# Adaptive-norm attention and convolution block with a product-key expert layer

A Trainium2 kernel in raw Bass, and a series of changes to it. Each change is traced through the code, then its result is given.

The kernel drives five engine queues by hand and orders them with counting semaphores. In a first pass over the NK = 128 expert chunks, the tensor engine multiplies each chunk with tokens HALF to T - 1 in banks 6 and 7 alternately, the scalar engine applies Gelu, and the results are spilled to `gelu_dram`. A second pass repeats the product and the Gelu for tokens 0 to HALF - 1: `make_prod` multiplies the Gelu by dense gates, and `v_tile` accumulates the products with the value chunks in banks 0 to 3. Beside it, the GPSIMD engine gathers value rows and coefficients for the other tokens, and the vector engine sums them in `acc`, signalling each row with `row_added`. At the end `acc` is transposed into banks 4 to 7, both halves are added to `xt`, and the sync engine stores the eight blocks.

## The inputs

The reference program's inputs, by name, type and shape:

~~~text
x: float32 [1, 512, 1024]
c: float32 [1, 1024]
w_ada: float32 [1, 1024, 6144]
b_ada: float32 [1, 6144]
norm1_g: float32 [1, 1024]
w_in: float32 [1, 1024, 3080]
b_fgate: float32 [1, 8]
conv_w: float32 [1, 3, 512]
q_norm_g: float32 [1, 64]
k_norm_g: float32 [1, 64]
w_out: float32 [1, 1024, 1024]
norm2_g: float32 [1, 1024]
w_peer_q: float32 [1, 1024, 2048]
sub_keys_1: float32 [1, 128, 128]
sub_keys_2: float32 [1, 128, 128]
expert_u: float32 [1, 16384, 1024]
expert_v: float32 [1, 16384, 1024]
~~~

## The kernel

This version passes the check below. Parts that the changes do not touch are left out, as marked.

~~~python
from contextlib import ExitStack
import concourse.bass as bass
from concourse import mybir
F32 = mybir.dt.float32
F32R = mybir.dt.float32r
BF16 = mybir.dt.bfloat16
U32 = mybir.dt.uint32
ALU = mybir.AluOpType
ACT = mybir.ActivationFunctionType
AX = mybir.AxisListType
P = 128
D = 1024
T = 512
DK = D // P
TT = T // P
HEADS = 8
HD = 64
CT = 4
TOPK = 16
NK = 128
PH = 8
EPS = 1e-6
LOWEST = -3.0e38
MASKED = -1.0e30
RING = 4
LINE = 1024
AREA = 107 * 1024 + 256
C_V, C_Q, C_CONV, C_OUT, C_PEER, C_U, C_E = 0, 4, 12, 24, 32, 48, 176
ADA = 48
LATE_PARTS = (2, 4, 5, 3)
HEAD_TILES = (2, 2, 4, 2, 2, 4, 2, 2)
OUT_TILES = (2, 2, 2, 2, 2, 1, 1, 0)
ADA_RING = 2
ADA_SUMMED = (7, 8)
TOK_GROUP = 8
TOK_BLOCK = 32
GROUP = 4
HALF = T // 2
PAIR = TT // 2
ROWS = 10
COEFS = 4
COEF_RING = 8
BEHIND = 5
POOL_LO = 2
PAIRED = 2
U_A2, U_T, U_B, U_C = 31, 33, 36, 100
BODY_CHUNKS = 16
BODY_GROUPS = 8
GROUPS = HALF // TOK_GROUP
BLOCKS = HALF // TOK_BLOCK
TAKE_GROUPS = 8
SCORE_RING = 3
DECAY_RING = 4
SM_C, SM_BADA, SM_G1, SM_G2, SM_CW, SM_GQ, SM_GK, SM_BF = 0, 8, 56, 64, 72, 84, 85, 86
SM_N = SM_BF + 1
def build(nc, x_t, small, w_fg, sub_keys, w_ada, w_front, out_t):
    gelu_dram = nc.dram_tensor("gelu_spill", (NK, P, HALF), F32).ap()
    decay_dram = nc.dram_tensor("decay_rows", (HEADS, T), F32).ap()
    gate_dram = nc.dram_tensor("gate_spill", (NK // GROUP, P, BLOCKS, GROUP * TOK_BLOCK), F32).ap()
    with ExitStack() as ctx:
        def sb(name, shape, dt):
            return ctx.enter_context(nc.sbuf_tensor(name, shape, dt))
        def sem(name):
            return ctx.enter_context(nc.semaphore(name))
# ... lines 65 to 89 left out
        def at(name, kib, shape, dt):
            n = 4 if dt != BF16 else 2
            for d in shape[1:]:
                n *= d
            assert area + kib * 1024 + n <= area + AREA, (name, area, kib, n)
            return nc.alloc_sbuf_tensor_at(name, shape, dt, offset=int(area + kib * 1024))
# ... lines 96 to 155 left out
        prod = at("prod", 4, [P, RING, HALF], F32)
        value = at("value", 22, [P, PAIRED, D], F32)
        rows = [at(f"rows{m}", (14, 18, 30, 34, 38, 42, 46, 50, 54, 58)[m], [P, D], F32) for m in range(ROWS)]
        acc = at("acc", 86, [P, PAIR, D], F32)
        coef = at("coef", 94, [P, PAIR, P], F32)
        gate_of = at("gate_of", 95, [P, PAIR, P], F32)
        expert = at("expert", 102, [P, 3, HALF], F32)
        row_at = at("row_at", 105, [P, HALF], U32)
        coef_at = at("coef_at", 106, [P, HALF], U32)
        token = sb("token", [P, PAIR], F32)
        zero = sb("zero", [P, 1], F32)
        ps = ctx.enter_context(nc.psum_tensor("ps", [P, 8, 512], F32))
        second_v = ps[:, 4, 0:PH * TOPK].rearrange("p (h b) -> p h b", b=TOPK)
        index_of = ps[:, 4, PH * TOPK:3 * PH * TOPK].rearrange("p (k a h) -> p k a h", k=2, h=PH)
        tok = ps[:, 5, 0:4 * TAKE_GROUPS * TOK_GROUP].rearrange("p (m n) -> p m n", m=4)
        raw_loaded = [sem(f"raw_loaded{s}") for s in range(RING)]
        hi_ready = sem("hi_ready")
        lo_ready = sem("lo_ready")
        chunk_used = sem("chunk_used")
        small_in = sem("small_in")
        x_in = sem("x_in")
        wfg_in = sem("wfg_in")
        keys_in = sem("keys_in")
        consts = sem("consts")
        exp_c = sem("exp_c")
        silu_ready = sem("silu_ready")
        ada1_in = [sem(f"ada1_in{k}") for k in range(2 * DK)]
        ada1_summed = sem("ada1_summed")
        ada1_done = sem("ada1_done")
        ada2_in = [sem(f"ada2_in{k}") for k in range(ADA_RING)]
        ada2_used = sem("ada2_used")
# ... lines 187 to 237 left out
        gate_exp = sem("gate_exp")
        gates_ready = sem("gates_ready")
        slots_done = sem("slots_done")
        slots_taken = sem("slots_taken")
        gate_hi_ready = sem("gate_hi_ready")
        gelu_done = sem("gelu_done")
        gelu_stored = [sem(f"gelu_stored{s}") for s in range(RING)]
        onehot_ready = sem("onehot_ready")
        scat_done = sem("scat_done")
        scat_hi_taken = sem("scat_hi_taken")
        scat_added = sem("scat_added")
        gate_stored = [sem(f"gate_stored{b}") for b in range(2)]
        gate_in = [sem(f"gate_in{b}") for b in range(2)]
        values_loaded = [sem(f"values_loaded{s}") for s in range(RING)]
        values_ready = sem("values_ready")
        values_used = sem("values_used")
        zero_ready = sem("zero_ready")
        prod_ready = sem("prod_ready")
        token_ready = sem("token_ready")
        places_ready = sem("places_ready")
        row_in = [sem(f"row_in{s}") for s in range(ROWS)]
        coef_in = [sem(f"coef_in{b}") for b in range(COEF_RING)]
        u_lo_ready = sem("u_lo_ready")
        row_added = sem("row_added")
        out_done = sem("out_done")
        out_ready = sem("out_ready")
        stored = sem("stored")
        QK_BANKS = (0, 1, 2, 7)
        def sh(part, k):
            return mod[:, part * DK + k:part * DK + k + 1]
        before, twice = 2, (2, 5)
        def step_chunks(h):
            first = before + h + sum(h > k for k in twice)
            return [first] + ([first + 1] if h in twice else [])
        def chunks_to_take(h):
            return [before - 1] if h == 0 else step_chunks(h - 1)
        def head_tiles(h):
            return range(sum(HEAD_TILES[:h]), sum(HEAD_TILES[:h + 1]))
        def out_tiles(j):
            first = sum(HEAD_TILES) + sum(OUT_TILES[:j])
            return range(first, first + OUT_TILES[j])
        def lo_parts(n, k):
            if n == 0 and k < DK // 2:
                return alo_first_ready, k + 1
            return alo_ready, n * DK + k + 1 - DK // 2
        def conv_bank(n):
            return (6, 5)[n] if n < before else n % 2
        def conv_taken(n):
            return ((cgate_ready, z_ready, yconv_ready)[n % 3], n // 3 + 1)
        def groups_after(m):
            return range(m * BODY_GROUPS // BODY_CHUNKS, (m + 1) * BODY_GROUPS // BODY_CHUNKS)
        def group_gates(s, half):
            t0 = s % GROUP * TOK_GROUP + half * 4
            return gblock[:, s // GROUP % 2, :].rearrange("p (i t) -> p i t", t=TOK_BLOCK)[:, :, t0:t0 + 4]
        def group_sums(part, half):
            both = ps[:, 2 * half:2 * half + 2, :].rearrange("p b (t n) -> p (b t) n", n=2 * NK)
            return both[:, :, part * NK:(part + 1) * NK].rearrange("p t n -> p n t")
        block = ctx.enter_context(nc.Block())
        @block.sync
        def _(sp):
            def load(c, slot, lo_before):
                if lo_before is not None:
                    sp.wait_ge(lo_ready, lo_before)
                sp.dma_start(raw[:, slot, :], w_front[c]).then_inc(raw_loaded[slot], 16)
            def load_again(e, s):
                if isinstance(e, int) and e < POOL_LO + RING:
                    sp.wait_ge(lo_ready, C_E + e - RING + 1)
                else:
                    sp.wait_ge(u_lo_ready, e - (POOL_LO + RING - 1))
                sp.dma_start(raw[:, s % RING, :], w_front[C_U + e]).then_inc(raw_loaded[s % RING], 16)
            def values_load(e, s):
                if not isinstance(e, int) or e >= RING:
                    sp.wait_ge(values_ready, e - (RING - 1))
                sp.dma_start(values_in[:, s % RING, :], w_front[C_E + e]).then_inc(values_loaded[s % RING], 16)
            def load_front(c):
                load(c, c % RING, c - RING + 1 if c >= RING else None)
            sp.dma_start(sm[:, :], small).then_inc(small_in, 16)
            sp.dma_start(xt[:, :, :], x_t).then_inc(x_in, 16)
            def ada_rows(k, part):
                return w_ada[k * P:(k + 1) * P, part * D:(part + 1) * D]
            for half in range(2):
                for k in range(DK):
                    rows = w_ada[k * P:(k + 1) * P, 0:2 * D].rearrange("p (s c) -> p s c", s=2)
                    sp.dma_start(ada1[:, half * DK + k, :].rearrange("p (s c) -> p s c", s=2),
                                 rows[:, :, half * D // 2:(half + 1) * D // 2]).then_inc(ada1_in[half * DK + k], 16)
                    if half and k == DK // 2:
                        load_front(2)
                if half == 0:
                    load_front(0)
# ... lines 327 to 331 left out
            def decay_load(h):
                d = h % DECAY_RING
                if h >= DECAY_RING:
                    sp.wait_ge(logits_taken, 4 * (h - DECAY_RING + 1))
                sp.dma_start(decay[:, d, :], decay_dram[h:h + 1, :].to_broadcast([P, T])).then_inc(decay_in[d], 16)
# ... lines 337 to 345 left out
            def ada_load(a):
                if a >= ADA_RING:
                    sp.wait_ge(ada2_used, a - ADA_RING + 1)
                sp.dma_start(ada2[:, a % ADA_RING, :], ada_rows(a % DK, LATE_PARTS[a // DK]))\
                  .then_inc(ada2_in[a % ADA_RING], 16)
# ... lines 351 to 364 left out
            for c in range(C_OUT + RING + DK, C_U + 7):
                load_front(c)
            def u_step(e, q, s, again=None):
                if again is None:
                    load(C_U + 7 + e, (s + 3) % RING, C_U + 4 + e)
                elif again < 6:
                    load_again(again, again)
                sp.wait_ge(gelu_done, e + 3)
                sp.dma_start(gelu_dram[e], gout[:, s, :]).then_inc(gelu_stored[s], 16)
            def gate_store(b, buf):
                sp.wait_ge(scat_added, 8 * b + 10)
                sp.dma_start(gate_dram.rearrange("g p b n -> b p g n")[b],
                             gblock[:, buf, :].rearrange("p (g n) -> p g n", n=GROUP * TOK_BLOCK))\
                  .then_inc(gate_stored[buf], 16)
# ... lines 379 to 387 left out
            def gate_load(g, buf):
                sp.dma_start(gates[:, buf, :, :], gate_dram[g]).then_inc(gate_in[buf], 16)
            for e in range(U_C, NK):
                u_step(e, e // RING, e % RING, again=e - (NK - 7) if e >= NK - 7 else None)
                if e == U_C + 10:
# ... lines 393 to 396 left out
                    for f in range(RING):
                        values_load(f, f)
            def v_step(e, s, chunk=True, values=True, group=None):
                if chunk:
                    load_again(e + 6, s + 6)
                if values:
                    values_load(e + 4, s + 4)
                if group is not None:
                    sp.wait_ge(prod_ready, e + 1)
                    gate_load(group, s // GROUP % 2)
            def group_after(g8, s):
                return g8 * 2 + (s // GROUP + 2) if s % GROUP == GROUP - 1 else None
            for e in range(8):
                v_step(e, e, group=group_after(0, e))
            with sp.Fori(1, NK // 8 - 1) as i:
                for s in range(8):
                    v_step(i * 8 + s, s, group=group_after(i, s))
            for e in range(NK - 8, NK):
                v_step(e, e % 8, chunk=e + 6 < NK, values=e + 4 < NK)
            for j in range(DK):
                sp.wait_ge(out_ready, 2 * (j + 1))
                sp.dma_start(out_t[j * P:(j + 1) * P, :], xt[:, j, :]).then_inc(stored, 16)
            sp.wait_ge(stored, 16 * DK)
        @block.gpsimd
        def _(pool):
            g = nc.gpsimd
            g.memset(ones[:, :], 1.0).then_inc(consts, 1)
            g.memset(ident[:, :], 0.0).then_inc(consts, 1)
            g.memset(identb[:, :], 0.0).then_inc(consts, 1)
            g.memset(head_ones[:, :], 0.0).then_inc(consts, 1)
            g.memset(maskb[:, :], 0.0).then_inc(consts, 1)
            g.memset(zbuf[:, 0:2], 0.0).then_inc(consts, 1)
            g.iota(iota_key[:, :], [[1, NK]], base=0, channel_multiplier=0,
                   allow_small_or_imprecise_dtypes=True).then_inc(consts, 1)
            g.iota(iota_slot[:, :], [[1, TOPK]], base=0, channel_multiplier=0,
                   allow_small_or_imprecise_dtypes=True).then_inc(consts, 1)
            pool.wait_ge(consts, 8)
            g.affine_select(out=ident[:, :], in_=ident[:, :], compare_op=ALU.not_equal, fill=1.0, base=0,
# ... lines 435 to 443 left out
            def lo_part(c, s):
                pool.wait_ge(hi_ready, c + 1)
                g.tensor_tensor(wlo[:, s, :], raw[:, s, :], whi[:, s, :].bitcast(F32), ALU.subtract)\
                 .then_inc(lo_ready, 1)
            pool.wait_ge(consts, 13)
            g.iota(token[:, :], [[P, PAIR]], base=0, channel_multiplier=1,
                   allow_small_or_imprecise_dtypes=True).then_inc(token_ready, 1)
            pool.wait_ge(token_ready, 1)
            for c in range(RING):
# ... lines 453 to 461 left out
            pool.wait_ge(ahi_ready, DK // 2)
            pool.wait_ge(lo_ready, 2 * RING)
            for h in range(HEADS):
                other = slice((1 - h % 2) * HD, (2 - h % 2) * HD)
# ... lines 466 to 472 left out
            def fetch_row(m):
                n, t, slot = m // PAIR, m % PAIR, m % ROWS
                if m >= ROWS:
                    pool.wait_ge(row_added, m - ROWS + 1)
                g.indirect_dma_start(rows[slot][:, :], None, w_front.rearrange("c p n -> (c p) n"),
                                     bass.IndirectOffsetOnAxis(row_at[:, t * P + n:t * P + n + 1], 0))\
                 .then_inc(row_in[slot], 16)
            def fetch_coef(m):
                n, t = m // PAIR, m % PAIR
                g.indirect_dma_start(coef[:, t, n:n + 1], None,
                                     gelu_dram.rearrange("e p (t o) -> (e p t) o", o=1),
                                     bass.IndirectOffsetOnAxis(coef_at[:, t * P + n:t * P + n + 1], 0))\
                 .then_inc(coef_in[n // COEFS % COEF_RING], 16)
# ... lines 486 to 501 left out
        def _(act):
            a = nc.scalar
            def split(c, slot, loads, used):
                act.wait_ge(raw_loaded[slot], 16 * loads)
                if used is not None:
                    act.wait_ge(chunk_used, used)
                a.activation(whi[:, slot, :], raw[:, slot, :], ACT.Copy).then_inc(hi_ready, 1)
            def split_front(c):
                split(c, c % RING, c // RING + 1, c - RING + 1 if c >= RING else None)
# ... lines 511 to 518 left out
            def square(out, k):
                a.activation(out, xt[:, k, :], ACT.Square).then_inc(sq_ready, 1)
            def norm_root(n, out, bank):
                act.wait_ge(ss_ready, n + 1)
                a.activation(out, ps[:, bank, :], ACT.Sqrt, bias=eps[:, :], scale=1.0 / D).then_inc(std_ready, 1)
# ... lines 524 to 561 left out
            def head_root(i):
                act.wait_ge(qss_ready, i + 1)
                if i >= 2:
                    act.wait_ge(qk_ready, i - 1)
                a.activation(std[:, i % 2, :], ps[:, 3 + i % 2, :], ACT.Sqrt, bias=eps[:, :], scale=1.0 / HD)\
                 .then_inc(qstd_ready, 1)
# ... lines 568 to 628 left out
            def scores_take(c):
                act.wait_ge(scores_done, c + 1)
                if c >= SCORE_RING:
                    act.wait_ge(scores_ranked, c - SCORE_RING + 1)
                a.activation(scores[:, c % SCORE_RING, :], ps[:, 2 + c % 2, :], ACT.Copy).then_inc(scores_taken, 1)
# ... lines 634 to 642 left out
            def u_step(e, q, s):
                split(None, (s + 3) % RING, q + (C_U // RING + 1 + (s >= 1)), e + C_U)
                act.wait_ge(chunk_used, e + (C_U + 1))
                act.wait_ge(gelu_stored[s], 16 * (q + 1))
                a.activation(gout[:, s, :], ps[:, 6 + s % 2, 0:HALF], ACT.Gelu).then_inc(gelu_done, 1)
            with act.Fori(0, U_A2 // RING) as i:
                for s in range(RING):
                    u_step(i * RING + s, i, s)
            def weights_exp(pair):
                act.wait_ge(topk_done, pair + 1)
                some = slice(pair * HALF, (pair + 1) * HALF)
                a.activation(picked[:, 2, some], picked[:, 2, some], ACT.Exp).then_inc(gate_exp, 1)
            for e in range(U_A2 // RING * RING, U_B):
                u_step(e, e // RING, e % RING)
                if e == U_A2:
                    weights_exp(0)
                if e == U_T + 1:
                    act.wait_ge(slots_done, 1)
                    a.activation(gate_hi[:, :], ps[:, 2, 0:HALF], ACT.Copy).then_inc(gate_hi_ready, 1)
            def take_scatter(g, s):
                for half in range(2):
                    act.wait_ge(scat_done, g * 2 + (half + 5))
                    a.activation(group_gates(s, half), group_sums(0, half), ACT.Copy).then_inc(scat_hi_taken, 1)
# ... lines 666 to 675 left out
            def again_split(e, q, s):
                act.wait_ge(raw_loaded[s], 16 * (q + (C_E // RING + 1)))
                if isinstance(e, int) and e < PAIRED:
                    act.wait_ge(chunk_used, C_E + e - RING + 1)
                else:
                    act.wait_ge(chunk_used, e + (C_E - PAIRED + 1))
                a.activation(whi[:, s % PAIRED, :], raw[:, s, :], ACT.Copy).then_inc(hi_ready, 1)
            def value_take(e, q, s):
                act.wait_ge(values_loaded[s], 16 * (q + 1))
                if not isinstance(e, int) or e >= PAIRED:
                    act.wait_ge(values_used, e - (PAIRED - 1))
                a.activation(value[:, s % PAIRED, :], values_in[:, s, :], ACT.Copy).then_inc(values_ready, 1)
            def u_last(e):
                act.wait_ge(chunk_used, e + (C_U + 1))
                act.wait_ge(gelu_stored[e % RING], 16 * (e // RING + 1))
                a.activation(gout[:, e % RING, :], ps[:, 6 + e % 2, 0:HALF], ACT.Gelu).then_inc(gelu_done, 1)
            def v_step(e, q, s, chunk=True, take=True):
                act.wait_ge(chunk_used, e + (C_E + 1))
                if not isinstance(e, int) or e >= RING:
                    act.wait_ge(prod_ready, e - (RING - 1))
                else:
                    act.wait_ge(gelu_stored[s], 16 * (NK // RING + 1))
                a.activation(gout[:, s, :], ps[:, 6 + s % 2, 0:HALF], ACT.Gelu).then_inc(gelu_done, 1)
                if chunk:
                    again_split(e + PAIRED, q + (s + PAIRED) // RING, (s + PAIRED) % RING)
                if take:
                    value_take(e + 1, q + (s + 1) // RING, (s + 1) % RING)
            u_step(NK - RING, NK // RING - 1, 0)
            for e in range(NK - RING + 1, NK):
                if e < NK - 1:
                    again_split(e - (NK - RING + 1), 0, e - (NK - RING + 1))
                u_last(e)
            value_take(0, 0, 0)
            for e in range(RING):
                v_step(e, 0, e)
                if e == 1:
                    weights_exp(1)
            with act.Fori(1, NK // RING - 1) as i:
# ... lines 714 to 718 left out
        def _(dve):
# ... lines 720 to 727 left out
            dve.drain()
            v.tensor_tensor(silu[:, 0, :], sm[:, SM_C:SM_C + DK], silu[:, 2, :], ALU.mult).then_inc(silu_ready, 1)
            def add_square(k):
                dve.wait_ge(sq_ready, DK + k + 1)
                if k == 0:
                    v.tensor_copy(sqsum[:, :], sq2[:, 0, :]).then_inc(sq_added, 1)
                else:
                    dve.drain()
                    v.tensor_tensor(sqsum[:, :], sqsum[:, :], sq2[:, k % 2, :], ALU.add).then_inc(sq_added, 1)
            def norm_reciprocal(n):
                dve.wait_ge(std_ready, n + 1)
                v.reciprocal((rstd, rstd2)[n][:, :], (std[:, 0, :], std2[:, :])[n])
            def make_hraw(n, k):
                if n == 0 and 2 <= k < DK // 2 + 2:
                    dve.wait_ge(ahi_ready, k - 1)
                elif k >= 2:
                    dve.wait_ge(*lo_parts(n, k - 2))
                v.scalar_tensor_tensor((hraw, hraw2)[n][:, k % 2, :], xt[:, k, :], gs[:, n, k:k + 1],
                                       (rstd, rstd2)[n][:, :],
                                       ALU.mult, ALU.mult).then_inc(hraw_ready, 1)
            def make_alo(n, k, part):
                dve.wait_ge(ahi_ready, n * DK + k + 1)
                v.scalar_tensor_tensor(alo[:, k, :], (hraw, hraw2)[n][:, k % 2, :], sh(part, k),
                                       ahi[:, k, :].bitcast(F32),
                                       ALU.add, ALU.subtract).then_inc(alo_ready, 1)
            def modulated(n, part, first, beyond):
                for k in range(first, beyond + 1):
                    if k < beyond:
                        make_hraw(n, k)
                    if k > first and (n, k - 1) >= (0, DK // 2):
                        make_alo(n, k - 1, part)
            def ada_term(total, k, tile, ready):
                if k == 0:
                    ins = v.tensor_scalar(total, tile, silu[:, 0, 0:1], None, ALU.mult)
                else:
                    ins = v.scalar_tensor_tensor(total, tile, silu[:, 0, k:k + 1], total, ALU.mult, ALU.add)
                if ready is not None:
                    ins.then_inc(ready, 1)
            def take_mod(n, done, bank=7):
                first = LATE_PARTS[n] * DK
                dve.wait_ge(adasum_done, done)
                v.tensor_tensor(mod[:, first:first + DK], ps[:, bank, first:first + DK],
                                sm[:, SM_BADA + first:SM_BADA + first + DK], ALU.add).then_inc(mod_ready, 1)
            def first_ada(half, k):
                dve.wait_ge(ada1_in[half * DK + k], 16)
                dve.drain()
                ada_term(adasum1[:, half, :, :].rearrange("p s c -> p (s c)"), k, ada1[:, half * DK + k, :],
                         ada1_summed if k == ADA_SUMMED[half] - 1 else None)
            def first_mod(half):
                def columns(x):
                    return x.rearrange("p (s k) -> p s k", s=2)[:, :, half * DK // 2:(half + 1) * DK // 2]
                dve.wait_ge(ada1_done, half + 1)
                v.tensor_tensor(columns(mod[:, 0:2 * DK]), columns(ps[:, 7, 0:2 * DK]),
                                columns(sm[:, SM_BADA:SM_BADA + 2 * DK]), ALU.add).then_inc(mod_ready, 1)
                dve.drain()
                k0 = half * DK // 2
                v.scalar_tensor_tensor(gs[:, 0, k0:k0 + DK // 2], mod[:, DK + k0:DK + k0 + DK // 2], 1.0,
                                       sm[:, SM_G1 + k0:SM_G1 + k0 + DK // 2], ALU.add, ALU.mult)
                dve.drain()
# ... lines 787 to 812 left out
            def head_squares_lo(i):
                if i >= 2:
                    dve.wait_ge(qss_ready, i - 1)
                dve.wait_ge(qsq_hi_ready, i + 1)
                v.tensor_tensor(qsq_lo[:, i % 2, :], sq[:, i % 2, :], qsq_hi[:, i % 2, :].bitcast(F32), ALU.subtract)\
                 .then_inc(qsq_lo_ready, 1)
            def head_normed(i):
# ... lines 820 to 823 left out
                if i >= CT:
                    v.scalar_tensor_tensor(kn[:, i % CT, :], ps[:, QK_BANKS[i % 4], :], sm[:, SM_GK:SM_GK + 1], rstd[:, :],
                                           ALU.mult, ALU.mult).then_inc(qk_ready, 1)
                    return
                for b in range(2):
# ... lines 829 to 853 left out
            def conv_lo(n):
                i = n // 3
                if n % 3 == 2:
                    dve.wait_ge(yconv_hi, i + 1)
                    v.tensor_tensor(ylo[:, i, :], yconv[:, :], yhi[:, i, :].bitcast(F32), ALU.subtract)\
                     .then_inc(yconv_lo, 1)
            def ada_late(tiles):
                for a in tiles:
                    if a % DK == 0 and DK <= a < 3 * DK:
                        dve.wait_ge(adasum_done, a // DK)
                    dve.wait_ge(ada2_in[a % ADA_RING], 16 * (a // ADA_RING + 1))
                    dve.drain()
                    ada_term((adasum2 if a < 3 * DK else adasum3)[:, :], a % DK, ada2[:, a % ADA_RING, :], ada2_used)
            def heads_lo(pair):
                k = CT + pair
                dve.wait_ge(att_hi, pair + 1)
                v.tensor_tensor(ylo[:, k, :], ps[:, 6, :], yhi[:, k, :].bitcast(F32), ALU.subtract)\
                 .then_inc(att_lo, 1)
# ... lines 872 to 1003 left out
            for k in range(2):
                v.tensor_copy(slots[:, k, :], ps[:, k, 0:HALF]).then_inc(slots_taken, 1)
            dve.wait_ge(gate_hi_ready, 1)
            v.tensor_tensor(gate_lo[:, :], ps[:, 2, 0:HALF], gate_hi[:, :].bitcast(F32), ALU.subtract)\
# ... lines 1008 to 1010 left out
            def take_tokens(i):
                dve.drain()
                for k in range(2):
                    v.tensor_copy(tok[:, k, :], slots[:, k, bass.ts(i, taken)])
                v.tensor_copy(tok[:, 2, :], gate_hi[:, bass.ts(i, taken)].bitcast(F32))
                v.tensor_copy(tok[:, 3, :], gate_lo[:, bass.ts(i, taken)].bitcast(F32))
                dve.drain()
            def make_onehots(g, s):
# ... lines 1019 to 1027 left out
                v.tensor_tensor(o[:, :, NK:2 * NK], same, hi, ALU.mult)
                v.tensor_tensor(o[:, :, 2 * NK:3 * NK], same, lo, ALU.mult).then_inc(onehot_ready, 1)
            def add_lo(g, s):
                for half in range(2):
                    dve.wait_ge(scat_hi_taken, g * 2 + (half + 1))
                    v.tensor_tensor(group_gates(s, half), group_gates(s, half), group_sums(1, half), ALU.add)\
                     .then_inc(scat_added, 1)
            def scatter_steps(i, final=False):
                for s in range(TAKE_GROUPS):
                    if s + 1 < TAKE_GROUPS:
                        make_onehots(i * TAKE_GROUPS + (s + 1), s + 1)
                    elif not final:
                        take_tokens(i + 1)
                        make_onehots(i * TAKE_GROUPS + TAKE_GROUPS, 0)
                    add_lo(i * TAKE_GROUPS + s, s)
# ... lines 1043 to 1062 left out
            def make_prod(e):
                g, s = e // GROUP, e % GROUP
                dve.wait_ge(gelu_done, NK + 3 + e)
                if s == 0:
                    dve.wait_ge(gate_in[g % 2], 16 * (g // 2 + 1))
                if e >= PAIRED:
                    dve.wait_ge(values_used, e - PAIRED + 1)
                v.tensor_tensor(prod[:, e % PAIRED, :].rearrange("p (b t) -> p b t", t=TOK_BLOCK),
                                gout[:, e % RING, :].rearrange("p (b t) -> p b t", t=TOK_BLOCK),
                                gates[:, g % 2, :, s * TOK_BLOCK:(s + 1) * TOK_BLOCK], ALU.mult).then_inc(prod_ready, 1)
            def again_lo(e):
                dve.wait_ge(hi_ready, C_E + e + 1)
                v.tensor_tensor(wlo[:, e % PAIRED, :], raw[:, e % RING, :], whi[:, e % PAIRED, :].bitcast(F32),
                                ALU.subtract).then_inc(u_lo_ready, 1)
            def scale_coefs(b):
                dve.wait_ge(coef_in[b % COEF_RING], 16 * PAIR * COEFS * (b // COEF_RING + 1))
                some = slice(b * COEFS, (b + 1) * COEFS)
                v.tensor_tensor(coef[:, :, some], coef[:, :, some], gate_of[:, :, some], ALU.mult)
                dve.drain()
            def add_rows(n):
                if n % COEFS == 0:
                    scale_coefs(n // COEFS)
                for t in range(PAIR):
                    m = n * PAIR + t
                    dve.wait_ge(row_in[m % ROWS], 16 * (m // ROWS + 1))
                    row, factor = rows[m % ROWS][:, :], coef[:, t, n:n + 1]
                    if n == 0:
                        v.tensor_scalar(acc[:, t, :], row, factor, None, ALU.mult).then_inc(row_added, 1)
                    else:
                        v.scalar_tensor_tensor(acc[:, t, :], row, factor, acc[:, t, :], ALU.mult, ALU.add)\
                         .then_inc(row_added, 1)
            def rows_done(e):
                return max(0, e - BEHIND) * NK // (NK - BEHIND)
            for e in range(NK):
                make_prod(e)
                if e + PAIRED < NK:
                    again_lo(e + PAIRED)
                if e == 3:
                    weights_normed(1)
                    dve.drain()
                    v.tensor_copy(gate_of[:, :, :].rearrange("p t n -> p (t n)"), fetched[2])
                    dve.drain()
                for n in range(rows_done(e), rows_done(e + 1)):
                    dve.drain()
                    add_rows(n)
            for j in range(DK):
                dve.wait_ge(out_done, j // 2 + 1)
                for f in range(2):
                    total = ps[:, 4 * f + j // 2, j % 2 * HALF:(j % 2 + 1) * HALF]
                    x_j = xt[:, j, f * HALF:(f + 1) * HALF]
                    v.scalar_tensor_tensor(x_j, total, sh(5, j), x_j, ALU.mult, ALU.add).then_inc(out_ready, 1)
        @block.tensor
        def _(pe):
            mm = nc.tensor.matmul
            pe.sem_inc(scat_done, 4)
            def column(k):
                return slice(k * P, (k + 1) * P)
            def product(out, pairs):
                for n, ((shi, slo), (mhi, mlo)) in enumerate(pairs):
                    mm(out, shi, mhi, start=n == 0, stop=False)
                    mm(out, shi, mlo, start=False, stop=False)
                    last = mm(out, slo, mhi, start=False, stop=n == len(pairs) - 1)
                return last
            def weights(slot, k):
                return whi[:, slot, column(k)], wlo[:, slot, column(k)]
            def project(c, out, hi, lo):
                pe.wait_ge(lo_ready, c + 1)
                product(out, [(weights(c % RING, k), (hi[:, k, :], lo[:, k, :])) for k in range(DK)])\
                    .then_inc(chunk_used, 1)
            def project_as_ready(chunks, outs, hi, lo, waits):
                for n, (k, hi_wait, lo_wait) in enumerate(waits):
                    def lo_product(c, out):
                        last = mm(out, weights(c % RING, k)[0], lo[:, k, :], start=False, stop=n == DK - 1)
                        if n == DK - 1:
                            last.then_inc(chunk_used, 1)
                    pe.wait_ge(*(lo_wait if n else hi_wait))
                    for c, out in zip(chunks, outs):
                        if n == 0:
                            pe.wait_ge(lo_ready, c + 1)
                        wh, wl = weights(c % RING, k)
                        mm(out, wh, hi[:, k, :], start=n == 0, stop=False)
# ... lines 1144 to 1146 left out
                    if n == 0:
                        pe.wait_ge(*lo_wait)
                        for c, out in zip(chunks, outs):
                            lo_product(c, out)
            def modulation(total, first, bank=7):
                for k in range(total.shape[-1] // P):
                    n = first + k
                    last = mm(ps[:, bank, n:n + 1], total[:, column(k)], ones[:, 0:1], start=True, stop=True)
                return last
            def late_modulation(n, total=adasum2, bank=7):
                pe.wait_ge(ada2_used, (n + 1) * DK)
                modulation(total, LATE_PARTS[n] * DK, bank).then_inc(adasum_done, 1)
            def first_modulation(half):
                rest = range(ADA_SUMMED[half], DK)
# ... lines 1161 to 1181 left out
            for c in range(C_V, C_Q):
                pe.wait_ge(lo_ready, c + 1)
                for half in range(2):
                    k = 2 * (c - C_V) + half
# ... lines 1186 to 1199 left out
            def head_squares(i):
                pe.wait_ge(qsq_lo_ready, i + 1)
                out = ps[:, 3 + i % 2, :]
                mm(out, head_ones_r[:, :], qsq_hi[:, i % 2, :], start=True, stop=False)
                mm(out, head_ones_r[:, :], qsq_lo[:, i % 2, :], start=False, stop=True).then_inc(qss_ready, 1)
            for i in range(2 * CT):
                if i < 3:
# ... lines 1207 to 1215 left out
            def logits(h, q):
                n = (q + 1) * P
                if 4 * h + q >= 2:
                    pe.wait_ge(logits_taken, 4 * h + q - 1)
                mm(ps[:, 2 + q % 2, 0:n], q_of[h][:, column(q)], kn[:, h // 2, 0:n], start=True, stop=False)
                mm(ps[:, 2 + q % 2, column(q)], identb[:, :], maskb[:, :], start=False, stop=True)\
                    .then_inc(logits_done, 1)
            def probs_transposed(h, k):
                pe.wait_ge(probs_ready, h + 1)
                if 4 * h + k >= 2:
                    pe.wait_ge(pt_taken, 4 * h + k - 1)
                for q in range(k, TT):
                    last = nc.tensor.transpose(ps[:, 4 + k % 2, column(q)], probs[h % 2][q][:, column(k)], ident[:, :])
                last.then_inc(pt_done, 1)
# ... lines 1230 to 1238 left out
            def conv_chunk(n):
                if n >= before + 2:
                    pe.wait_ge(*conv_taken(n - 2))
                project(C_CONV + n, ps[:, conv_bank(n), :], ahi, alo)
# ... lines 1243 to 1281 left out
            pe.wait_ge(sq_ready, 2 * DK)
            mm(ps[:, 2, :], ones[:, :], sq2[:, (DK - 1) % 2, :], start=False, stop=True).then_inc(ss_ready, 1)
            late_modulation(2, bank=6)
            def key_scores(c):
                pe.wait_ge(pq_taken, c + 1)
                if c >= 2:
                    pe.wait_ge(scores_taken, c - 1)
                for t in range(TT):
                    last = mm(ps[:, 2 + c % 2, column(t)], pq[:, c % 2, column(t)], keys[:, c % 2, :],
                              start=True, stop=True)
                last.then_inc(scores_done, 1)
            pe.wait_ge(keys_in, 16)
            project_as_ready([C_PEER, C_PEER + 1], [ps[:, 0, :], ps[:, 1, :]], ahi, alo,
                             [(k, (ahi_ready, DK + k + 1), lo_parts(1, k)) for k in range(DK)])
            key_scores(0)
            for c in range(2, 2 * PH):
                pe.wait_ge(pq_taken, c - 1)
                project(C_PEER + c, ps[:, c % 2, :], ahi, alo)
                key_scores(c - 1)
            key_scores(2 * PH - 1)
            pe.wait_ge(mod_ready, 6)
            def u_tile(e, s, tokens=slice(HALF, T), again=False):
                pe.wait_ge(gelu_done, e + 1)
                if again and (not isinstance(e, int) or e >= NK + POOL_LO):
                    pe.wait_ge(u_lo_ready, e - (NK + POOL_LO - 1))
                else:
                    pe.wait_ge(lo_ready, e + (C_U + 1))
                product(ps[:, 6 + s % 2, 0:HALF],
                        [(weights(s % RING, k), (ahi[:, k, tokens], alo[:, k, tokens])) for k in range(DK)])\
                    .then_inc(chunk_used, 1)
            def scatter(g, s):
                pe.wait_ge(onehot_ready, g + 1)
                for k in range(TOK_GROUP):
                    o = onehot[:, s % 2, k, :]
                    if k % 4 == 0:
                        pe.wait_ge(scat_added, g * 2 + (k // 4 + 1))
                    last = mm(ps[:, k // 2, k % 2 * 2 * NK:(k % 2 + 1) * 2 * NK], o[:, 0:NK], o[:, NK:3 * NK],
                              start=True, stop=True)
                    if k % 4 == 3:
                        last.then_inc(scat_done, 1)
            with pe.Fori(0, U_A2 // RING) as i:
                for s in range(RING):
                    u_tile(i * RING + s, s)
# ... lines 1325 to 1338 left out
            with pe.Fori(U_C // RING, NK // RING) as i:
                for s in range(RING):
                    u_tile(i * RING + s, s)
            def v_tile(e, s, final=False):
                pe.wait_ge(prod_ready, e + 1)
                pe.wait_ge(values_ready, e + 1)
                slot = s % PAIRED
                for j in range(DK):
                    last = mm(ps[:, j // 2, j % 2 * HALF:(j % 2 + 1) * HALF], value[:, slot, column(j)],
                              prod[:, slot, :], start=False, stop=final, skip_group_check=True)
                    if final and j % 2 == 1:
                        if j == 1:
                            pe.wait_ge(row_added, PAIR * NK)
                            pe.wait_ge(gelu_done, 2 + 2 * NK)
                        for i in (j - 1, j):
                            for t in range(PAIR):
                                at_i = slice(i % 2 * HALF + t * P, i % 2 * HALF + (t + 1) * P)
                                turned = nc.tensor.transpose(ps[:, 4 + j // 2, at_i], acc[:, t, column(i)], ident[:, :])
                        turned.then_inc(out_done, 1)
                if not final:
                    last.then_inc(values_used, 1)
            def again(e, s):
                u_tile(e + NK, s % PAIRED, tokens=slice(0, HALF), again=True)
            pe.wait_ge(zero_ready, 1)
            pe.wait_ge(scat_added, 2 + 2 * GROUPS)
            for b in range(DK // 2):
                mm(ps[:, b, 0:1], ident[:, :], zero[:, :], start=True, stop=True)
            for e in range(PAIRED):
                again(e, e)
            with pe.Fori(0, NK // PAIRED - 1) as i:
                for s in range(PAIRED):
                    v_tile(i * PAIRED + s, s)
                    again(i * PAIRED + (s + PAIRED), s)
            for e in range(NK - PAIRED, NK):
                v_tile(e, e, final=e == NK - 1)
def kernel(x, c, w_ada, b_ada, norm1_g, w_in, b_fgate, conv_w, q_norm_g, k_norm_g,
           w_out, norm2_g, w_peer_q, sub_keys_1, sub_keys_2, expert_u, expert_v):
    import numpy as np
    import concourse.bacc as bacc
    from concourse.bass_utils import run_bass_kernel_spmd
    def tiles(w):
        n = w.shape[1] // P
        return w.reshape(DK, P, n, P).transpose(2, 1, 0, 3).reshape(n, P, D)
    def features(w):
        return w.reshape(-1, P).T
# ... lines 1384 to 1392 left out
    small = np.concatenate([
        features(c[0]), features(b_ada[0]), features(norm1_g[0]), features(norm2_g[0]),
        conv_w[0].reshape(3, CT, P).transpose(2, 1, 0).reshape(P, 3 * CT),
        np.tile(q_norm_g[0], P // HD)[:, None], np.tile(k_norm_g[0], P // HD)[:, None],
# ... lines 1397 to 1407 left out
    aps = [nc.dram_tensor(n, a.shape, F32, kind="ExternalInput").ap() for n, a in arrays.items()]
    out_t = nc.dram_tensor("out_t", (D, T), F32, kind="ExternalOutput").ap()
# ... lines 1410 to 1413 left out
~~~

## The check

Each version is built for the chip and then run in the instruction-level simulator with its race detector on. The run must end, and the outputs must be finite and agree with the reference within bounds. A version can fail by a data race (a PSUM bank conflict among them), a semaphore race, a deadlock, NaN or inf, wrong values, a read of memory that it has not written, or a refusal by the build. The simulator fills memory that was never written with NaN and refuses most reads of bytes that still belong to an earlier tile.

## Change 1, to the kernel above

~~~diff
--- before.py
+++ after.py
@@ -168,6 +168,10 @@
         second_v = ps[:, 4, 0:PH * TOPK].rearrange("p (h b) -> p h b", b=TOPK)
         index_of = ps[:, 4, PH * TOPK:3 * PH * TOPK].rearrange("p (k a h) -> p k a h", k=2, h=PH)
         tok = ps[:, 5, 0:4 * TAKE_GROUPS * TOK_GROUP].rearrange("p (m n) -> p m n", m=4)
+        BANK = D // 2
+        sums = [ps[:, 4:6, :].rearrange("p b n -> p (b n)"), ps[:, 7, :]]
+        def u_again(s):
+            return ps[:, 6, s % PAIRED * HALF:(s % PAIRED + 1) * HALF]
         raw_loaded = [sem(f"raw_loaded{s}") for s in range(RING)]
         hi_ready = sem("hi_ready")
         lo_ready = sem("lo_ready")
@@ -695,7 +699,7 @@
                     act.wait_ge(prod_ready, e - (RING - 1))
                 else:
                     act.wait_ge(gelu_stored[s], 16 * (NK // RING + 1))
-                a.activation(gout[:, s, :], ps[:, 6 + s % 2, 0:HALF], ACT.Gelu).then_inc(gelu_done, 1)
+                a.activation(gout[:, s, :], u_again(s), ACT.Gelu).then_inc(gelu_done, 1)
                 if chunk:
                     again_split(e + PAIRED, q + (s + PAIRED) // RING, (s + PAIRED) % RING)
                 if take:
@@ -1086,11 +1090,15 @@
                     m = n * PAIR + t
                     dve.wait_ge(row_in[m % ROWS], 16 * (m // ROWS + 1))
                     row, factor = rows[m % ROWS][:, :], coef[:, t, n:n + 1]
-                    if n == 0:
-                        v.tensor_scalar(acc[:, t, :], row, factor, None, ALU.mult).then_inc(row_added, 1)
-                    else:
-                        v.scalar_tensor_tensor(acc[:, t, :], row, factor, acc[:, t, :], ALU.mult, ALU.add)\
-                         .then_inc(row_added, 1)
+                    parts = [(slice(0, D), sums[0])] if t == 0 else \
+                        [(slice(BANK, D), acc[:, 1, BANK:D]), (slice(0, BANK), sums[1])]
+                    for some, so_far in parts:
+                        total = acc[:, t, some] if n == NK - 1 else so_far
+                        if n == 0:
+                            last = v.tensor_scalar(total, row[:, some], factor, None, ALU.mult)
+                        else:
+                            last = v.scalar_tensor_tensor(total, row[:, some], factor, so_far, ALU.mult, ALU.add)
+                    last.then_inc(row_added, 1)
             def rows_done(e):
                 return max(0, e - BEHIND) * NK // (NK - BEHIND)
             for e in range(NK):
@@ -1300,13 +1308,13 @@
                 key_scores(c - 1)
             key_scores(2 * PH - 1)
             pe.wait_ge(mod_ready, 6)
-            def u_tile(e, s, tokens=slice(HALF, T), again=False):
+            def u_tile(e, s, tokens=slice(HALF, T), out=None, again=False):
                 pe.wait_ge(gelu_done, e + 1)
                 if again and (not isinstance(e, int) or e >= NK + POOL_LO):
                     pe.wait_ge(u_lo_ready, e - (NK + POOL_LO - 1))
                 else:
                     pe.wait_ge(lo_ready, e + (C_U + 1))
-                product(ps[:, 6 + s % 2, 0:HALF],
+                product(ps[:, 6 + s % 2, 0:HALF] if out is None else out,
                         [(weights(s % RING, k), (ahi[:, k, tokens], alo[:, k, tokens])) for k in range(DK)])\
                     .then_inc(chunk_used, 1)
             def scatter(g, s):
@@ -1358,7 +1366,7 @@
                 if not final:
                     last.then_inc(values_used, 1)
             def again(e, s):
-                u_tile(e + NK, s % PAIRED, tokens=slice(0, HALF), again=True)
+                u_tile(e + NK, s % PAIRED, tokens=slice(0, HALF), out=u_again(s), again=True)
             pe.wait_ge(zero_ready, 1)
             pe.wait_ge(scat_added, 2 + 2 * GROUPS)
             for b in range(DK // 2):
~~~

The change keeps the running row sums of `add_rows` in PSUM through `sums`, except the upper half of the second sum, which stays in `acc` until all of `acc` is written at the last row, and places second-pass `u_tile` outputs in alternating halves of bank 6 through `u_again`. Two things are to be checked: whether banks 4, 5 and 7 have no other user while `sums` is live, and whether `gelu_done` keeps matmul writes and Gelu reads of bank 6 apart.

In the second pass `v_tile` accumulates into `ps[:, j // 2, ...]`, banks 0 to 3, `again` writes bank 6, and the transposes into `ps[:, 4 + j // 2, at_i]` follow `pe.wait_ge(row_added, PAIR * NK)`. The first `add_rows` comes behind `make_prod(5)`, whose `gelu_done` threshold NK + 8 lies past the last first-pass Gelu of bank 7. The last row goes to `acc`, so banks 4, 5 and 7 are left to the sums.

The store wait `sp.wait_ge(gelu_done, e + 3)` shows that Gelu e brings the count to e + 3. Tile 129 waits for 129 + 1 = 130, which Gelu 127 supplies, so `again(1)` starts without Gelu 128 and writes columns 256 to 511 of bank 6. Gelu 128 waits for `chunk_used` at C_E + 1, which tile 128 completes, and for `gelu_stored[0]`, then reads columns 0 to 255 of the same bank. Neither side waits for the other. The Trainium skill's page "PSUM — Partial Sum Buffer" states that two engines in one bank and quadrant collide even at disjoint columns.

Verdict: it fails with a data race.

Result: the version failed with a data race.

~~~text
PsumBankConflict: PSUM bank conflict (core 0): Activation READ(ps) and the earlier PE WRITE(ps) both use PSUM bank 6, partitions 0-31, and nothing orders them: the earlier instruction is PE instruction #4880 and engine Activation is only synchronized with PE instructions through #4860. Two engines may not access one 2048-byte PSUM bank within the same 32-partition quadrant at the same time, reads included and whether or not their bytes overlap (here partitions 0-127 on PE and 0-127 on Activation): the bank is one single-ported RAM per partition and the hardware does not arbitrate. On trn2 the NEFF runs to completion and NRT reports TRAINIUM_NC_ERROR_TYPE_PSUM_COLLISION (NRT_EXEC_COMPLETED_WITH_ERR, code 1004), a colliding read can return corrupted data and a colliding Activation or DVE write is mostly dropped; measured for every pairing of a PE write, an Activation read or write and a DVE read or write in one block, clean across quadrants and across banks. Order the two with a semaphore wait, or put them on different banks. (neuron-cc's scheduler fences such pairs, in a pass concourse does not run; Tile serializes the accesses to each PSUM bank.)
[cut]
~~~

## Change 2, to the kernel above

~~~diff
--- before.py
+++ after.py
@@ -413,8 +413,8 @@
                     v_step(i * 8 + s, s, group=group_after(i, s))
             for e in range(NK - 8, NK):
                 v_step(e, e % 8, chunk=e + 6 < NK, values=e + 4 < NK)
-            for j in range(DK):
-                sp.wait_ge(out_ready, 2 * (j + 1))
+            for n, j in enumerate((4, 5, 6, 7, 0, 1, 2, 3)):
+                sp.wait_ge(out_ready, 2 * (n + 1))
                 sp.dma_start(out_t[j * P:(j + 1) * P, :], xt[:, j, :]).then_inc(stored, 16)
             sp.wait_ge(stored, 16 * DK)
         @block.gpsimd
~~~

The change makes the sync engine store the column blocks of `xt` to `out_t` in the order 4 to 7, then 0 to 3, with the `out_ready` thresholds counted by position. Two things are to be checked: whether `out_ready` at `2 * (n + 1)` means both halves of `xt[:, j, :]` hold their final values, and whether every block is stored once before the wait on `stored` ends.

The vector engine's last loop takes j from 0 to 7 and updates `x_j = xt[:, j, f * HALF:(f + 1) * HALF]` for f = 0 and f = 1, each with `.then_inc(out_ready, 1)`. Block j is therefore final at `out_ready` = 2 * (j + 1). At position n = 0 the new loop waits for 2 and stores j = 4, whose two updates bring the count to 9 and 10. Positions 1 to 3 store blocks 5, 6 and 7 at 4, 6 and 8, where 12, 14 and 16 are needed.

The only wait in the iteration that updates block 4 is `dve.wait_ge(out_done, j // 2 + 1)`, a threshold of 3 that the tensor engine supplies. Nothing there refers to `stored`. The store's read of `xt[:, 4, :]` and the vector engine's write of the same elements are thus unordered, and the store can send the block without its expert sum.

The eight positions name each block once, and 8 * 16 = 128 = `16 * DK`, so the last wait counts every store. It does not repair what the early ones read.

Verdict: it fails with a data race.

Result: the version failed with a data race.

~~~text
RaceCondition: Single-core race (core 0)
WRITE(xt) without proper synchronization with prior op READ(xt) that updates stored to 16, but this WRITE only waited on stored >= 0. The prior op is SDMA packets on HWDGE queue of SP (qSPDynamicHW) engines 0,1,2,3,4,5,6,7,8,9,10,11,12,13,14,15 (#661 on engine 0).
Prior Instruction I-1073 :  SP DMACopy wait:S[out_ready]>=2 out=[dt.float32@out_t_set+262144:[[512, 128], [1, 512]]] in=[dt.float32@xt_set+2048:[[4096, 128], [1, 512]]] queue=qSPDynamicHW mode=Copy oob_is_err=True cce_op=AluOpType.bypass single_packet=False ant_dge_precooked=True  update:S[stored]+=16
[cut]
~~~

## Change 3, to the kernel above

~~~diff
--- before.py
+++ after.py
@@ -168,6 +168,9 @@
         second_v = ps[:, 4, 0:PH * TOPK].rearrange("p (h b) -> p h b", b=TOPK)
         index_of = ps[:, 4, PH * TOPK:3 * PH * TOPK].rearrange("p (k a h) -> p k a h", k=2, h=PH)
         tok = ps[:, 5, 0:4 * TAKE_GROUPS * TOK_GROUP].rearrange("p (m n) -> p m n", m=4)
+        BANK = D // 2
+        sums = [ps[:, 4:6, :].rearrange("p b n -> p (b n)"), ps[:, 7, :]]
+        u_again = ps[:, 6, 0:HALF]
         raw_loaded = [sem(f"raw_loaded{s}") for s in range(RING)]
         hi_ready = sem("hi_ready")
         lo_ready = sem("lo_ready")
@@ -695,7 +698,7 @@
                     act.wait_ge(prod_ready, e - (RING - 1))
                 else:
                     act.wait_ge(gelu_stored[s], 16 * (NK // RING + 1))
-                a.activation(gout[:, s, :], ps[:, 6 + s % 2, 0:HALF], ACT.Gelu).then_inc(gelu_done, 1)
+                a.activation(gout[:, s, :], u_again, ACT.Gelu).then_inc(gelu_done, 1)
                 if chunk:
                     again_split(e + PAIRED, q + (s + PAIRED) // RING, (s + PAIRED) % RING)
                 if take:
@@ -1300,13 +1303,13 @@
                 key_scores(c - 1)
             key_scores(2 * PH - 1)
             pe.wait_ge(mod_ready, 6)
-            def u_tile(e, s, tokens=slice(HALF, T), again=False):
-                pe.wait_ge(gelu_done, e + 1)
+            def u_tile(e, s, tokens=slice(HALF, T), out=None, again=False):
+                pe.wait_ge(gelu_done, e + (2 if again and (not isinstance(e, int) or e > NK) else 1))
                 if again and (not isinstance(e, int) or e >= NK + POOL_LO):
                     pe.wait_ge(u_lo_ready, e - (NK + POOL_LO - 1))
                 else:
                     pe.wait_ge(lo_ready, e + (C_U + 1))
-                product(ps[:, 6 + s % 2, 0:HALF],
+                product(ps[:, 6 + s % 2, 0:HALF] if out is None else out,
                         [(weights(s % RING, k), (ahi[:, k, tokens], alo[:, k, tokens])) for k in range(DK)])\
                     .then_inc(chunk_used, 1)
             def scatter(g, s):
@@ -1358,7 +1361,7 @@
                 if not final:
                     last.then_inc(values_used, 1)
             def again(e, s):
-                u_tile(e + NK, s % PAIRED, tokens=slice(0, HALF), again=True)
+                u_tile(e + NK, s % PAIRED, tokens=slice(0, HALF), out=u_again, again=True)
             pe.wait_ge(zero_ready, 1)
             pe.wait_ge(scat_added, 2 + 2 * GROUPS)
             for b in range(DK // 2):
~~~

The change puts every second-pass `u_tile` output in the one region `u_again` of bank 6, raises the `gelu_done` threshold for those tiles after the first, and defines `sums` without using it. Two things are to be checked: whether each Gelu read of `u_again` finishes before the next tile's matmuls overwrite it, and whether the scalar engine can always reach the raised `gelu_done` without waiting on that later tile.

The store wait `sp.wait_ge(gelu_done, e + 3)` shows that Gelu e raises the count to e + 3. Tile NK + i with i of 1 or more, in a loop register or not, waits for NK + i + 2, which is Gelu NK + i - 1. Tile NK keeps NK + 1, which is Gelu NK - 2, the last first-pass reader of bank 6; Gelu NK - 1 reads bank 7. Gelu NK + i waits for `chunk_used` at C_E + i + 1, its own finished tile. Write and read of `u_again` alternate strictly.

Before Gelu NK + k, with k = i - 1, the scalar engine needs tile NK + k, the split of chunk k + 1 (tile NK + k - 1), `values_used` at k - 1 (`v_tile` k - 2) and, from k = 4, `prod_ready` at k - 3 (product k - 4). The loads it needs stand behind `u_lo_ready` and `values_ready` at k - 3 at most and products up to k - 5. The tensor engine issues `again(0)`, `again(1)`, then `v_tile` k followed by `again` k + 2. Every tile and `v_tile` in that list stands before tile NK + i, so no wait leads back to it. `sums` is only a view and touches nothing.

Verdict: it passes the check.

Result: the version passed the check.

## Change 4, on top of change 3

~~~diff
--- before.py
+++ after.py
@@ -1309,7 +1309,7 @@
                     pe.wait_ge(u_lo_ready, e - (NK + POOL_LO - 1))
                 else:
                     pe.wait_ge(lo_ready, e + (C_U + 1))
-                product(ps[:, 6 + s % 2, 0:HALF] if out is None else out,
+                product(ps[:, 6 + s % 2, 0:HALF],
                         [(weights(s % RING, k), (ahi[:, k, tokens], alo[:, k, tokens])) for k in range(DK)])\
                     .then_inc(chunk_used, 1)
             def scatter(g, s):
@@ -1361,7 +1361,7 @@
                 if not final:
                     last.then_inc(values_used, 1)
             def again(e, s):
-                u_tile(e + NK, s % PAIRED, tokens=slice(0, HALF), out=u_again, again=True)
+                u_tile(e + NK, s % PAIRED, tokens=slice(0, HALF), again=True)
             pe.wait_ge(zero_ready, 1)
             pe.wait_ge(scat_added, 2 + 2 * GROUPS)
             for b in range(DK // 2):
~~~

The change returns the second-pass `u_tile` output to `ps[:, 6 + s % 2, 0:HALF]` and drops the `out` argument from `again`, while the Gelu in `v_step` keeps reading `u_again`. Two things are to be checked: whether the Gelu of each tile reads the bank that tile's `product` wrote, and whether the `gelu_done` and `chunk_used` waits order every write of bank 6 against its reads.

`again(e, s)` passes `s % PAIRED`, so `product` writes `ps[:, 6 + s % 2, 0:HALF]`: even tiles land in bank 6, odd tiles in bank 7. `v_step` reads `u_again`, which is `ps[:, 6, 0:HALF]`, for every s. An even tile matches. When the Gelu of tile NK + 1 runs, its own product is in bank 7, while bank 6 still holds tile NK's product. `gout` for the odd chunk becomes the Gelu of the chunk before it. `make_prod` multiplies it by the odd chunk's gates, and `v_tile` applies the odd chunk's value rows. This happens for 64 of the 128 chunks.

For the order, tile NK + i with i of 1 or more waits for `gelu_done` at NK + i + 2, so Gelu NK + i - 1 is over. Gelu NK + i waits for `chunk_used` at C_E + i + 1, so its tile is complete. Tile NK waits for Gelu NK - 2, the last earlier reader of bank 6. No access collides and the run ends, with the outputs of tokens 0 to HALF - 1 built from the wrong activations.

Verdict: it gives wrong values.

Result: the version gave wrong values.

~~~text
output 0 (1, 512, 1024): relative error 2.329e-01 (under 2e-2 is asked for); farthest at (0, 241, 546): 97.3152084350586 for -64.39152526855469
~~~

## Change 5, on top of change 3

~~~diff
--- before.py
+++ after.py
@@ -698,7 +698,7 @@
                     act.wait_ge(prod_ready, e - (RING - 1))
                 else:
                     act.wait_ge(gelu_stored[s], 16 * (NK // RING + 1))
-                a.activation(gout[:, s, :], u_again, ACT.Gelu).then_inc(gelu_done, 1)
+                a.activation(gout[:, s, :], ps[:, 6 + s % 2, 0:HALF], ACT.Gelu).then_inc(gelu_done, 1)
                 if chunk:
                     again_split(e + PAIRED, q + (s + PAIRED) // RING, (s + PAIRED) % RING)
                 if take:
~~~

The change makes the Gelu in the scalar engine's `v_step` read `ps[:, 6 + s % 2, 0:HALF]`, while second-pass `u_tile` outputs stay in `u_again`. Two things are to be checked: whether the bank read for each `s` is the one the tensor engine wrote for that tile, and whether the `gelu_done` threshold in `u_tile` still protects `u_again` until its contents have been read.

Every `again` call passes `out=u_again`, so all second-pass products go to `ps[:, 6, 0:HALF]`. The Gelu in `v_step` now reads `ps[:, 6 + s % 2, 0:HALF]`. For s = 0 and 2 that is the same region. For s = 1 and 3 it is bank 7, into which no second-pass tile writes its product. The last `u_tile` placed there was the first pass's tile NK - 1, computed for tokens HALF to T - 1. The Gelu of 64 of the 128 second-pass chunks therefore works on something other than its tile's product.

The threshold `e + 2` makes tile NK + i, for i of 1 or more, wait for Gelu NK + i - 1. That counts Gelus and says nothing of the region they read. An even tile's contents are read before the next write; an odd tile's contents are overwritten, by the next tile or after the last one by the transposes, without having been read.

The waits still keep bank 6 free of overlapping accesses, and bank 7 has no writer before the transposes, so the run ends. `make_prod` then multiplies foreign activations by the odd chunks' gates, and tokens 0 to HALF - 1 come out wrong.

Verdict: it gives wrong values.

Result: the version gave wrong values.

~~~text
output 0 (1, 512, 1024): relative error 2.248e-01 (under 2e-2 is asked for); farthest at (0, 241, 546): 98.3771743774414 for -64.39152526855469
~~~

## Change 6, on top of change 3

~~~diff
--- before.py
+++ after.py
@@ -1089,11 +1089,15 @@
                     m = n * PAIR + t
                     dve.wait_ge(row_in[m % ROWS], 16 * (m // ROWS + 1))
                     row, factor = rows[m % ROWS][:, :], coef[:, t, n:n + 1]
-                    if n == 0:
-                        v.tensor_scalar(acc[:, t, :], row, factor, None, ALU.mult).then_inc(row_added, 1)
-                    else:
-                        v.scalar_tensor_tensor(acc[:, t, :], row, factor, acc[:, t, :], ALU.mult, ALU.add)\
-                         .then_inc(row_added, 1)
+                    parts = [(slice(0, D), sums[0])] if t == 0 else \
+                        [(slice(BANK, D), acc[:, 1, BANK:D]), (slice(0, BANK), sums[1])]
+                    for some, so_far in parts:
+                        total = acc[:, t, some] if n == NK - 1 else so_far
+                        if n == 0:
+                            last = v.tensor_scalar(total, row[:, some], factor, None, ALU.mult)
+                        else:
+                            last = v.scalar_tensor_tensor(total, row[:, some], factor, so_far, ALU.mult, ALU.add)
+                    last.then_inc(row_added, 1)
             def rows_done(e):
                 return max(0, e - BEHIND) * NK // (NK - BEHIND)
             for e in range(NK):
~~~

The change keeps the running row sums of `add_rows` in PSUM through `sums`, leaves the upper half of the second sum in `acc`, and writes all of `acc` at the last row. Two things are to be checked: whether banks 4, 5 and 7 are free of other accesses while `sums` is live, and whether `acc` is complete when `row_added` reaches `PAIR * NK`.

`add_rows(0)` first runs at e = 5, after `make_prod(5)` has waited for `gelu_done` at NK + 8. That count includes Gelu NK - 1, the last first-pass reader of bank 7. From there on `v_tile` writes banks 0 to 3, `again` writes `u_again` in bank 6, and Gelu reads bank 6. The transposes into banks 4 to 7 stand behind `pe.wait_ge(row_added, PAIR * NK)`. Banks 4, 5 and 7 belong to the vector engine alone, and `dve.drain()` before each `add_rows(n)` settles the sum that the next row reads.

Row n = 0 writes the sums without reading them. At n = NK - 1 `total` is `acc[:, t, some]`: all D columns for t = 0, then `BANK:D` and `0:BANK` for t = 1. `last.then_inc(row_added, 1)` fires once per row and t, so 256 = PAIR * NK comes with the final part. The Trainium skill's page "PSUM — Partial Sum Buffer" calls this engine's queue strict FIFO and permits one PSUM tensor input; `row` lies in SBUF, `so_far` is that one. `acc` is complete when the transposes start.

Verdict: it passes the check.

Result: the version passed the check.

## Change 7, on top of change 6

~~~diff
--- before.py
+++ after.py
@@ -1313,7 +1313,7 @@
                     pe.wait_ge(u_lo_ready, e - (NK + POOL_LO - 1))
                 else:
                     pe.wait_ge(lo_ready, e + (C_U + 1))
-                product(ps[:, 6 + s % 2, 0:HALF] if out is None else out,
+                product(ps[:, 6 + s % 2, 0:HALF],
                         [(weights(s % RING, k), (ahi[:, k, tokens], alo[:, k, tokens])) for k in range(DK)])\
                     .then_inc(chunk_used, 1)
             def scatter(g, s):
~~~

The change makes `u_tile` write `ps[:, 6 + s % 2, 0:HALF]` whatever `out` it is given, while the second-pass Gelu reads `u_again` and `add_rows` keeps `sums[1]` in bank 7. Two things are to be checked: whether each second-pass Gelu reads the region its tile's `product` wrote, and whether no matmul touches bank 7 while `sums[1]` holds a running sum.

`again` passes `s % PAIRED` to `u_tile`, so even tiles go to bank 6 and odd tiles to bank 7, while `v_step` reads `u_again` in bank 6 for every s. The Gelu of an odd tile thus takes its predecessor's product. That fault is ordered by the waits and shows only when outputs are compared after the run, so the other place is met first.

`add_rows(0)` runs at e = 5 on the vector engine, after `make_prod(5)` and `again_lo(7)`, and for t = 1 writes `sums[1]`, all 512 columns of bank 7. `make_prod(5)` follows Gelu NK + 5, so tiles up to NK + 5 are over. The next odd tile, NK + 7, waits for `u_lo_ready` at 6, which `again_lo(7)` supplies before `add_rows(0)`, and for `gelu_done` at NK + 9, which is Gelu NK + 6. The `v_tile` before it needs product 5. None of these waits covers `row_added`. Its first matmul can write bank 7 while the vector engine writes it, a collision by the Trainium skill's page "PSUM — Partial Sum Buffer", and it overwrites columns 0 to 255 of the running sum.

Verdict: it fails with a data race.

Result: the version failed with a data race.

~~~text
PsumBankConflict: PSUM bank conflict (core 0): PE WRITE(ps) and the earlier DVE WRITE(ps) both use PSUM bank 7, partitions 0-31, and nothing orders them: the earlier instruction is DVE instruction #1057 and engine PE is only synchronized with DVE instructions through #1053. Two engines may not access one 2048-byte PSUM bank within the same 32-partition quadrant at the same time, reads included and whether or not their bytes overlap (here partitions 0-127 on DVE and 0-127 on PE): the bank is one single-ported RAM per partition and the hardware does not arbitrate. On trn2 the NEFF runs to completion and NRT reports TRAINIUM_NC_ERROR_TYPE_PSUM_COLLISION (NRT_EXEC_COMPLETED_WITH_ERR, code 1004), a colliding read can return corrupted data and a colliding Activation or DVE write is mostly dropped; measured for every pairing of a PE write, an Activation read or write and a DVE read or write in one block, clean across quadrants and across banks. Order the two with a semaphore wait, or put them on different banks. (neuron-cc's scheduler fences such pairs, in a pass concourse does not run; Tile serializes the accesses to each PSUM bank.)
[cut]
~~~

## Change 8, on top of change 6

~~~diff
--- before.py
+++ after.py
@@ -170,7 +170,8 @@
         tok = ps[:, 5, 0:4 * TAKE_GROUPS * TOK_GROUP].rearrange("p (m n) -> p m n", m=4)
         BANK = D // 2
         sums = [ps[:, 4:6, :].rearrange("p b n -> p (b n)"), ps[:, 7, :]]
-        u_again = ps[:, 6, 0:HALF]
+        def u_again(s):
+            return ps[:, 6, s % PAIRED * HALF:(s % PAIRED + 1) * HALF]
         raw_loaded = [sem(f"raw_loaded{s}") for s in range(RING)]
         hi_ready = sem("hi_ready")
         lo_ready = sem("lo_ready")
@@ -698,7 +699,7 @@
                     act.wait_ge(prod_ready, e - (RING - 1))
                 else:
                     act.wait_ge(gelu_stored[s], 16 * (NK // RING + 1))
-                a.activation(gout[:, s, :], u_again, ACT.Gelu).then_inc(gelu_done, 1)
+                a.activation(gout[:, s, :], u_again(s), ACT.Gelu).then_inc(gelu_done, 1)
                 if chunk:
                     again_split(e + PAIRED, q + (s + PAIRED) // RING, (s + PAIRED) % RING)
                 if take:
@@ -1365,7 +1366,7 @@
                 if not final:
                     last.then_inc(values_used, 1)
             def again(e, s):
-                u_tile(e + NK, s % PAIRED, tokens=slice(0, HALF), out=u_again, again=True)
+                u_tile(e + NK, s % PAIRED, tokens=slice(0, HALF), out=u_again(s), again=True)
             pe.wait_ge(zero_ready, 1)
             pe.wait_ge(scat_added, 2 + 2 * GROUPS)
             for b in range(DK // 2):
~~~

The change turns `u_again` into a function of `s`, so second-pass tiles alternate between the two halves of bank 6 for both the `product` write and the Gelu read. Two things are to be checked: whether both engines select the same half for each tile, and whether the `gelu_done` wait in `u_tile` keeps matmuls out of bank 6 while Gelu reads its other half.

The tensor engine calls `u_again(s)` with s of 0 or 1, where e is s or `i * PAIRED + (s + PAIRED)`, so the half is the parity of e. The scalar engine calls it with s from 0 to 3, the chunk's place in a ring of RING = 4, and `s % PAIRED` is again that parity. Both sides name columns 0 to 255 for even chunks and 256 to 511 for odd ones, each half HALF = 256 wide inside bank 6.

Gelu e raises `gelu_done` to e + 3. Tile NK + i with i of 1 or more waits for NK + i + 2, so Gelu NK + i - 1, the reader of the other half, has finished before its first matmul. Gelu NK + i waits for `chunk_used` at C_E + i + 1, so its tile's 24 matmuls are over. Tile NK waits for NK + 1, Gelu NK - 2, the last first-pass reader of bank 6. The transposes that reach bank 6 follow `pe.wait_ge(gelu_done, 2 + 2 * NK)`. Bank 6 has one engine in it at any time, and bank 7 stays with `sums[1]`.

Verdict: it passes the check.

Result: the version passed the check.
